# Regrouping the column blocks of the first adaLN and FFN1 pre-products, with the startup loads of `cc` and `vecs` moved to another DMA queue

A Trainium2 kernel in Tile, reviewed for correctness before it was run.

## The reference

~~~python
import jax, jax.numpy as jnp
from jax import lax
import numpy as np
D_MODEL = 2048
BATCH = 1
SEQ = 256
DEPTH = 1
GRID_W = 64
CTX_LEN = 256
HEAD_DIM = 128
MIX_WIDTH = D_MODEL
ATT_HEADS = MIX_WIDTH // 2 // HEAD_DIM
KV_HEADS = ATT_HEADS // 4
GROUP = ATT_HEADS // KV_HEADS
M_HEADS = (MIX_WIDTH - ATT_HEADS * HEAD_DIM) // HEAD_DIM
ATT_Q_W = ATT_HEADS * HEAD_DIM
KV_W = KV_HEADS * HEAD_DIM
M_W = M_HEADS * HEAD_DIM
N_GATES = 4 * M_HEADS
PROJ_WIDTH = ATT_Q_W + 2 * KV_W + 4 * M_W + N_GATES
SPLIT_POINTS = (ATT_Q_W, ATT_Q_W + KV_W, ATT_Q_W + 2 * KV_W, ATT_Q_W + 2 * KV_W + 2 * M_W,
                ATT_Q_W + 2 * KV_W + 3 * M_W, ATT_Q_W + 2 * KV_W + 4 * M_W)
AXIS_DIM = HEAD_DIM // 2
ROPE_THETA = 10000.0
Q_BLOCK = 128
MLSTM_CHUNK = 64
CONV_K = 5
D_FF = 256 * ((8 * D_MODEL // 3 + 255) // 256)
N_MOD = 9
RMS_EPS = 1e-6
kernel_name = 'hybrid_gqa_mlstm_macaron_dit_layer'
def rms_norm(x, g):
    xf = x.astype(jnp.float32)
    y = xf * lax.rsqrt(jnp.mean(xf * xf, axis=-1, keepdims=True) + RMS_EPS)
    return (y * g.astype(jnp.float32)).astype(x.dtype)
def adaln(x, g, mod, i):
    return rms_norm(x, g) * (1 + mod[:, i + 1, None, :]) + mod[:, i, None, :]
def half_step_ffn(x, mod, i, g, w_up, w_down):
    h = adaln(x, g, mod, i)
    a, b = jnp.split(h @ w_up, 2, axis=-1)
    return x + 0.5 * mod[:, i + 2, None, :] * ((jax.nn.silu(a) * b) @ w_down)
def axial_rope_tables(rows):
    row = jnp.repeat(jnp.arange(rows), GRID_W).astype(jnp.float32)
    col = jnp.tile(jnp.arange(GRID_W), rows).astype(jnp.float32)
    inv = jnp.power(ROPE_THETA, -jnp.arange(0, AXIS_DIM, 2, dtype=jnp.float32) / AXIS_DIM)
    ang_r = row[:, None] * inv[None, :]
    ang_c = col[:, None] * inv[None, :]
    return (jnp.cos(ang_r), jnp.sin(ang_r), jnp.cos(ang_c), jnp.sin(ang_c))
def rotate_half(x, cos, sin):
    x1, x2 = jnp.split(x, 2, axis=-1)
    c, s = cos[:, None, :], sin[:, None, :]
    return jnp.concatenate([x1 * c - x2 * s, x2 * c + x1 * s], axis=-1)
def apply_axial_rope(x, rope):
    cr, sr, cc, sc = rope
    xr, xcol = jnp.split(x.astype(jnp.float32), 2, axis=-1)
    return jnp.concatenate([rotate_half(xr, cr, sr), rotate_half(xcol, cc, sc)], axis=-1).astype(x.dtype)
def short_conv(x, w, b):
    y = lax.conv_general_dilated(x, w[:, None, :].astype(x.dtype), window_strides=(1,),
                                 padding=[(CONV_K // 2, CONV_K // 2)],
                                 dimension_numbers=('NWC', 'WIO', 'NWC'),
                                 feature_group_count=x.shape[-1])
    return y + b
def mixer_projections(h, w_in, q_gain, k_gain, conv_w, conv_b, gate_b, rope):
    B, T, _ = h.shape
    aq, ak, av, mqk, mv, mo, gt = jnp.split(h @ w_in, SPLIT_POINTS, axis=-1)
    aq = rms_norm(aq.reshape(B, T, ATT_HEADS, HEAD_DIM), q_gain)
    ak = rms_norm(ak.reshape(B, T, KV_HEADS, HEAD_DIM), k_gain)
    if rope is not None:
        aq = apply_axial_rope(aq, rope)
        ak = apply_axial_rope(ak, rope)
    av = av.reshape(B, T, KV_HEADS, HEAD_DIM)
    mq, mk = jnp.split(jax.nn.silu(short_conv(mqk, conv_w, conv_b)), 2, axis=-1)
    mq = mq.reshape(B, T, M_HEADS, HEAD_DIM)
    mk = mk.reshape(B, T, M_HEADS, HEAD_DIM) * HEAD_DIM ** -0.5
    mv = mv.reshape(B, T, M_HEADS, HEAD_DIM)
    mo = jax.nn.sigmoid(mo)
    gt = (gt.astype(jnp.float32) + gate_b.astype(jnp.float32)).reshape(B, T, 4, M_HEADS)
    ig_f = gt[:, :, 0]
    lf_f = jax.nn.log_sigmoid(gt[:, :, 1])
    ig_b = gt[:, :, 2]
    lf_b = jax.nn.log_sigmoid(gt[:, :, 3])
    return (aq, ak, av), (mq, mk, mv, mo, ig_f, lf_f, ig_b, lf_b)
def attend(q, k, v):
    s = jnp.einsum('bqhgd,bkhd->bhgqk', q, k, preferred_element_type=jnp.float32) * HEAD_DIM ** -0.5
    p = jax.nn.softmax(s, axis=-1).astype(v.dtype)
    return jnp.einsum('bhgqk,bkhd->bqhgd', p, v)
def latent_attention(q, k_all, v_all):
    B, T = q.shape[:2]
    qb = q.reshape(B, T // Q_BLOCK, Q_BLOCK, KV_HEADS, GROUP, HEAD_DIM).swapaxes(0, 1)
    out = lax.map(lambda blk: attend(blk, k_all, v_all), qb)
    return out.swapaxes(0, 1).reshape(B, T, ATT_Q_W)
def mlstm_chunk(carry, inp):
    C0, n0, m0 = carry
    q, k, v, ig, lf = inp
    L = q.shape[2]
    b = jnp.cumsum(lf, axis=-1)
    lower = jnp.tril(jnp.ones((L, L), dtype=bool))
    d_log = jnp.where(lower, b[..., :, None] - b[..., None, :] + ig[..., None, :], -jnp.inf)
    inter = b + m0[..., None]
    m = jnp.maximum(inter, jnp.max(d_log, axis=-1))
    s = jnp.einsum('bhld,bhsd->bhls', q, k) * jnp.exp(d_log - m[..., None])
    a = jnp.exp(inter - m)
    num = jnp.einsum('bhls,bhsd->bhld', s, v) + a[..., None] * jnp.einsum('bhld,bhde->bhle', q, C0)
    den = jnp.abs(jnp.sum(s, axis=-1) + a * jnp.einsum('bhld,bhd->bhl', q, n0))
    h = num / jnp.maximum(den, jnp.exp(-m))[..., None]
    g = b[..., -1:] - b + ig
    total = b[..., -1] + m0
    m_new = jnp.maximum(total, jnp.max(g, axis=-1))
    wg = jnp.exp(g - m_new[..., None])
    decay = jnp.exp(total - m_new)
    C_new = decay[..., None, None] * C0 + jnp.einsum('bhs,bhsd,bhse->bhde', wg, k, v)
    n_new = decay[..., None] * n0 + jnp.einsum('bhs,bhsd->bhd', wg, k)
    return (C_new, n_new, m_new), h
def mlstm_scan(q, k, v, ig, lf, state):
    B, T, H, d = q.shape
    nc = T // MLSTM_CHUNK
    def chunks(a):
        a = a.astype(jnp.float32).reshape((B, nc, MLSTM_CHUNK) + a.shape[2:])
        return jnp.moveaxis(jnp.moveaxis(a, 3, 2), 1, 0)
    state, h = lax.scan(mlstm_chunk, state, (chunks(q), chunks(k), chunks(v), chunks(ig), chunks(lf)))
    h = jnp.moveaxis(jnp.moveaxis(h, 0, 1), 2, 3).reshape(B, T, H, d)
    return h, state
def mlstm_bidir(q, k, v, ig_f, lf_f, ig_b, lf_b, s_f, s_b):
    h_f, s_f = mlstm_scan(q, k, v, ig_f, lf_f, s_f)
    flip = lambda a: jnp.flip(a, axis=1)
    h_b, s_b = mlstm_scan(flip(q), flip(k), flip(v), flip(ig_b), flip(lf_b), s_b)
    return (h_f + flip(h_b)).astype(q.dtype), s_f, s_b
def mixer_output(att, hm, mo, m_gain, w_out):
    B, T = att.shape[:2]
    hm = rms_norm(hm, m_gain.reshape(M_HEADS, HEAD_DIM)) * mo.reshape(B, T, M_HEADS, HEAD_DIM)
    return jnp.concatenate([att.reshape(B, T, ATT_Q_W), hm.reshape(B, T, M_W)], axis=-1) @ w_out
def setup_inputs(seed: int = 0) -> dict:
    key = jax.random.key(seed)
    ks = jax.random.split(key, 20)
    D = D_MODEL
    nrm = lambda k, shape, scale: jax.random.normal(k, shape, jnp.float32) * scale
    f_bias = jnp.linspace(3.0, 6.0, M_HEADS, dtype=jnp.float32)
    gate_sel = jnp.array([0.0, 1.0, 0.0, 1.0], jnp.float32)
    gate_b = (nrm(ks[16], (DEPTH, 4, M_HEADS), 0.1)
              + gate_sel[None, :, None] * f_bias[None, None, :]).reshape(DEPTH, N_GATES)
    return {
        'x': nrm(ks[0], (BATCH, SEQ, D), 1.0),
        'c': nrm(ks[1], (BATCH, D), 1.0),
        'ctx': nrm(ks[2], (BATCH, CTX_LEN, D), 1.0),
        'c_ctx': nrm(ks[3], (D,), 1.0),
        'w_mod': nrm(ks[4], (DEPTH, D, N_MOD * D), 0.5 * D ** -0.5),
        'b_mod': nrm(ks[5], (DEPTH, N_MOD * D), 0.02),
        'g_norm': 1.0 + nrm(ks[6], (DEPTH, 3, D), 0.02),
        'w_ffn1_up': nrm(ks[7], (DEPTH, D, 2 * D_FF), D ** -0.5),
        'w_ffn1_down': nrm(ks[8], (DEPTH, D_FF, D), D_FF ** -0.5),
        'w_ffn2_up': nrm(ks[9], (DEPTH, D, 2 * D_FF), D ** -0.5),
        'w_ffn2_down': nrm(ks[10], (DEPTH, D_FF, D), D_FF ** -0.5),
        'w_in': nrm(ks[11], (DEPTH, D, PROJ_WIDTH), D ** -0.5),
        'q_gain': 1.0 + nrm(ks[12], (DEPTH, HEAD_DIM), 0.02),
        'k_gain': 1.0 + nrm(ks[13], (DEPTH, HEAD_DIM), 0.02),
        'conv_w': nrm(ks[14], (DEPTH, CONV_K, 2 * M_W), CONV_K ** -0.5),
        'conv_b': nrm(ks[15], (DEPTH, 2 * M_W), 0.02),
        'gate_b': gate_b,
        'm_gain': 1.0 + nrm(ks[17], (DEPTH, M_W), 0.02),
        'w_out': nrm(ks[18], (DEPTH, MIX_WIDTH, D), MIX_WIDTH ** -0.5),
        'g_final': 1.0 + nrm(ks[19], (D,), 0.02),
    }
def reference(x, c, ctx, c_ctx, w_mod, b_mod, g_norm, w_ffn1_up, w_ffn1_down, w_ffn2_up, w_ffn2_down,
              w_in, q_gain, k_gain, conv_w, conv_b, gate_b, m_gain, w_out, g_final):
    B, T, _ = x.shape
    ROWS = T // GRID_W
    rope = axial_rope_tables(ROWS)
    silu_c = jax.nn.silu(c)
    silu_cc = jax.nn.silu(c_ctx)[None, :]
    zero_state = (jnp.zeros((B, M_HEADS, HEAD_DIM, HEAD_DIM), jnp.float32),
                  jnp.zeros((B, M_HEADS, HEAD_DIM), jnp.float32),
                  jnp.zeros((B, M_HEADS), jnp.float32))
    xl, xc = x, ctx
    for l in range(DEPTH):
        mod_l = (silu_c @ w_mod[l] + b_mod[l]).reshape(B, N_MOD, D_MODEL)
        mod_c = (silu_cc @ w_mod[l] + b_mod[l]).reshape(1, N_MOD, D_MODEL)
        xl = half_step_ffn(xl, mod_l, 0, g_norm[l, 0], w_ffn1_up[l], w_ffn1_down[l])
        xc = half_step_ffn(xc, mod_c, 0, g_norm[l, 0], w_ffn1_up[l], w_ffn1_down[l])
        hl = adaln(xl, g_norm[l, 1], mod_l, 3)
        hc = adaln(xc, g_norm[l, 1], mod_c, 3)
        mix = (w_in[l], q_gain[l], k_gain[l], conv_w[l], conv_b[l], gate_b[l])
        (aq_l, ak_l, av_l), m_l = mixer_projections(hl, *mix, rope)
        (aq_c, ak_c, av_c), m_c = mixer_projections(hc, *mix, None)
        hm_c, st_f, st_b = mlstm_bidir(*m_c[:3], *m_c[4:], zero_state, zero_state)
        hm_l, _, _ = mlstm_bidir(*m_l[:3], *m_l[4:], st_f, st_b)
        att_l = latent_attention(aq_l, jnp.concatenate([ak_c, ak_l], axis=1),
                                 jnp.concatenate([av_c, av_l], axis=1))
        xl = xl + mod_l[:, 5, None, :] * mixer_output(att_l, hm_l, m_l[3], m_gain[l], w_out[l])
        xl = half_step_ffn(xl, mod_l, 6, g_norm[l, 2], w_ffn2_up[l], w_ffn2_down[l])
        if l + 1 < DEPTH:
            Bc, Tc = aq_c.shape[:2]
            att_c = attend(aq_c.reshape(Bc, Tc, KV_HEADS, GROUP, HEAD_DIM), ak_c, av_c)
            xc = xc + mod_c[:, 5, None, :] * mixer_output(att_c, hm_c, m_c[3], m_gain[l], w_out[l])
            xc = half_step_ffn(xc, mod_c, 6, g_norm[l, 2], w_ffn2_up[l], w_ffn2_down[l])
    return rms_norm(xl, g_final)
_drawn_inputs = setup_inputs
def setup_inputs(seed=0):
    import zlib
    import numpy as np
    out = dict(_drawn_inputs(seed))
    spreads = {}
    factors = {'b_mod': 3.204,
     'g_norm': 8.0,
     'q_gain': 8.0,
     'k_gain': 8.0,
     'conv_b': 64.0,
     'm_gain': 64.0,
     'g_final': 8.395,
     'conv_w': 4.446}
    for name, (base, spread) in spreads.items():
        noise = np.random.default_rng([zlib.crc32(name.encode()), seed]).standard_normal(out[name].shape)
        drawn = base * np.exp(spread * noise) if base else spread * noise
        out[name] = __import__('jax').numpy.asarray(drawn.astype(out[name].dtype))
    for name, factor in factors.items():
        out[name] = (out[name] * factor).astype(out[name].dtype)
    return out
~~~

## The kernel before

This version passed the check below.

Parts that the change does not touch are left out, as marked.

~~~python
from contextlib import ExitStack
import numpy as np
import concourse.bass as bass
import concourse.tile as tile
from concourse import mybir
from concourse._compat import with_exitstack
F32 = mybir.dt.float32
F32R = mybir.dt.float32r
BF16 = mybir.dt.bfloat16
FP8 = mybir.dt.float8e5
AF = mybir.ActivationFunctionType
ALU = mybir.AluOpType
AX = mybir.AxisListType
PSUM = bass.MemoryType.PSUM
DRAM = bass.MemoryType.DRAM
P = 128
D = 2048
KT = D // P
T = 256
HD = 128
NH = 8
NKV = 2
GRID_W = 64
D_FF = 256 * ((8 * D // 3 + 255) // 256)
NF = D_FF // P
NPRE = 3
WAIT = 3
N_IDLE = 4
PACE = (4, 2), (12, 13), (19, 19), (27, 28), (35, 37), (41, 44), (49, 51), (56, 54), (62, 61), (67, 70), (70, 76), (71, 85), (76, 96)
PACE += (83, 102), (87, 109), (91, 118), (94, 130), (97, 144), (101, 152), (107, 163), (110, 170), (128, 181)
BLOCKS2 = tuple((k, k + 4) for k in range(0, 16, 4))
BLOCKS = ((0, 1), (1, 2)) + tuple((k, k + 2) for k in range(2, 16, 2))
FB = 4
CB = 512
NCB = D // CB
EPS = 1e-6
ISQ = HD ** -0.5
CTX, LAT = 0, 1
PAIRS = (((0, 0), (0, 1), (1, 1)), ((0, 0), (1, 0), (1, 1)))
AQ0, AK0, AV0, MQ0, MK0, MV0, MO0, GT0 = 0, 1024, 1280, 1536, 2560, 3584, 4608, 5632
@with_exitstack
def tile_layer(ctx: ExitStack, tc: tile.TileContext, I: dict, out: bass.AP):
    nc = tc.nc
    pool = lambda **k: tc.tile_pool(**k)
    cst = ctx.enter_context(pool(name="cst", bufs=1))
    wp = ctx.enter_context(pool(name="wp", bufs=2))
    sm = ctx.enter_context(pool(name="sm", bufs=2))
    banks = ExitStack()
    ps = {"mm": banks.enter_context(pool(name="ps", bufs=6, space=PSUM)), "tr": banks.enter_context(pool(name="pt", bufs=2, space=PSUM))}
    dr = ctx.enter_context(pool(name="dr", bufs=1, space=DRAM))
    edge = ctx.enter_context(pool(name="edge", bufs=1, side="right"))
    edge.tile([P, 56], F32, name="edge")
    def bank():
        return ps["mm"].tile([P, 512], F32, tag="mm", name="mm")
    def tbank():
        return ps["tr"].tile([P, 512], F32, tag="tr", name="tr")
    class Pinned:
        def __init__(self, engine):
            self.engine = engine
        def __getattr__(self, name):
            def issue(*a, **k):
                ins = getattr(self.engine, name)(*a, **k)
                tc.keep_in_program_order(ins)
                return ins
            return issue
    vector, tensor, scalar = [nc.vector], [nc.tensor], [nc.scalar]
    ident = cst.tile([P, P], F32, name="ident")
    ones = cst.tile([P, P], F32, name="ones")
    mhalf = cst.tile([P, 16], F32, name="mhalf")
    nc.gpsimd.memset(ones, 1.0)
    nc.gpsimd.memset(mhalf, -0.5)
# ... lines 72 to 75 left out
    vecs = cst.tile([P, 9 * KT + 3 * KT + 16 * 5 + 16 + NH], F32, name="vecs")
    bmT = vecs[:, 0:144].rearrange("p (c k) -> p c k", c=9)
    gnT = vecs[:, 144:192].rearrange("p (c k) -> p c k", c=3)
    cwT = vecs[:, 192:272].rearrange("p (m j) -> p m j", j=5)
    cbT = vecs[:, 272:288]
    mgT = vecs[:, 288:296]
    def raw_tile(n=2048):
        t = wp.tile([P, 2048], F32, tag="raw", name="raw", bufs=3)
        return t if n == 2048 else t[:, :n]
    def split(raw, n=2048):
        half = n // 2
        parts = []
        for h in range(2):
            hi = wp.tile([P, 1024], F32R, tag="hi", name="hi", bufs=4)[:, :half]
            lo = wp.tile([P, 1024], F32R, tag="lo", name="lo", bufs=4)[:, :half]
# ... lines 91 to 94 left out
        def at(w):
            h, o = divmod(w.start, half)
            return tuple(x[:, o : o + w.stop - w.start] for x in parts[h])
        return at
    beside = {"load": iter(()), "part": iter(())}
# ... lines 100 to 116 left out
            else:
                early.append((o, sl, mh, False, False))
                late.append((o, sh, ml, False, last))
        return early + late
    def products_by_triple(ps):
        return [m for o, sh, sl, mh, ml, first, last in ps for m in ((o, sh, mh, first, False), (o, sh, ml, False, False), (o, sl, mh, False, last))]
    def issue(ms, skip=False):
        for o, st_, mv, first, last in ms:
            tensor[0].matmul(o, st_, mv, start=first, stop=last, skip_group_check=skip)
    def in_parts(ms, n):
        assert len(ms) % n == 0
        for i in range(n):
            yield ms[i * len(ms) // n : (i + 1) * len(ms) // n]
    def rsqrt_mean(ss, n, width=1):
        r = sm.tile([P, 16], F32, tag="rstd", name="rstd", bufs=4)[:, :width]
        nc.gpsimd.tensor_scalar(r, ss, 1.0 / n, EPS, op0=ALU.mult, op1=ALU.add)
        nc.gpsimd.tensor_tensor(r, r, mhalf[:, :width], op=ALU.pow)
        return r
    def sumsq(dst, x, n=512):
        junk = sm.tile([P, 512], BF16, tag="junk", name="junk", bufs=1)
        scalar[0].activation(junk[:, :n], x, AF.Square, accum_out=dst)
    def normalised(x, ss4, act=False):
        s1 = sm.tile([P, 1], F32, tag="s1", name="s1")
        nc.vector.tensor_reduce(s1, ss4, axis=AX.X, op=ALU.add)
        r = rsqrt_mean(s1, D)
        if act:
            nc.scalar.activation(x, x, AF.Copy, scale=r)
        else:
            nc.vector.tensor_scalar(x, x, r, None, op0=ALU.mult)
    def sumsq4(x):
        ss4 = sm.tile([P, 4], F32, tag="ss4", name="ss4", bufs=4)
        for cb in range(NCB):
            sumsq(ss4[:, cb : cb + 1], x[:, cb * CB : (cb + 1) * CB])
        return ss4
    class Conditions:
        def __init__(self, half, load, at):
            self.half, self.load, self.at = half, load, at
    sm.tile([P, 16], F32, name="smpad", bufs=1)
    cc = sm.tile([32, P], F32, tag="gr", name="cc")
    tc.keep_in_program_order(nc.sync.dma_start(cc, I["cc"]))
    nc.scalar.activation(cc, cc, AF.Silu)
    SC = cst.tile([P, 3, 2, KT], F32, name="SC")
    SH = cst.tile([P, 3, 2, KT], F32, name="SH")
    cst.tile([P, 40], F32, name="cstpad")
    mod_rows = {i: dr.tile([2, D], F32, name=f"mod{i}") for i in (2, 5, 8)}
    mT = cst.tile([P, 9, 2, KT, 2], F32, name="mT")
    ccd = dr.tile([2, D], F32, name="ccd")
    def conditions(cB, h0, h1, seqs=(CTX, LAT)):
        for s in seqs:
            nc.sync.dma_start(cB[s], ccd[s, h0 * 1024 : h1 * 1024].partition_broadcast(P))
    def mod_half(raw, cB, junk, i, seqs, kt, h):
        for s in seqs:
            ins = nc.vector.scalar_tensor_tensor(junk() if junk else raw, raw, 1.0, cB[s], op0=ALU.mult, op1=ALU.mult, accum_out=mT[:, i, s, kt, h : h + 1], **({"saturate": False} if junk else {}))
            tc.keep_in_program_order(ins)
    def mod_sum(dst, i, s, kk):
        nc.vector.tensor_tensor(dst, mT[:, i, s, kk, 0], mT[:, i, s, kk, 1], op=ALU.add)
        nc.vector.tensor_tensor(dst, dst, bmT[:, i, kk], op=ALU.add)
    def scale_of(n, s, kk):
        vector[0].scalar_tensor_tensor(SC[:, n, s, kk], SC[:, n, s, kk], 1.0, gnT[:, n, kk], op0=ALU.add, op1=ALU.mult)
    def mod_items(items, load, raws, n_raws, cB, junk, pace, half=None):
        waits = 0
        done = 0
        late, ahead = [], []
        def step():
            if late and late[0][0] <= done:
                mod_rows_out(*late.pop(0)[1:])
        def fetch(i, kt, h):
            raw = raws()
            load(raw, I["w_mt"][i - 2, kt, :, h * 1024 : (h + 1) * 1024])
            ahead.append(raw)
        for item in items[:n_raws]:
            fetch(*item)
        for n, (i, kt, h) in enumerate(items):
            if cB.half(h) != half:
                half = cB.half(h)
                cB.load(half)
                waits += WAIT
            while done < np.interp(n, *zip((0, 0), *pace)) + waits:
                done += 1
# ... lines 196 to 201 left out
            left[i] -= 1
            if not left[i]:
                late += [(done + 2, i, s, v) for s, v in mod_end(i, seqs)]
        while late:
# ... lines 206 to 210 left out
    class Beside:
        def __init__(self, sp, i0, i1, tiles, pace):
            self.cB = sp.tile([P, 1024], F32, name="cBl", bufs=1)
# ... lines 214 to 235 left out
        def finish(self, n):
# ... lines 237 to 239 left out
            left[i] -= 1
            if not left[i]:
                self.late += [(self.done + 2, i, s, v) for s, v in mod_end(i, (LAT,))]
        def close(self, limit):
# ... lines 244 to 248 left out
        def steps(self):
            half = None
            while self.n < len(self.items) or self.due or self.late:
                while self.n < len(self.items):
                    h = self.items[self.n][2]
                    if h != half:
                        half = h
                        conditions({LAT: self.cB}, h, h + 1, (LAT,))
                        self.waits += WAIT
                    if self.n not in self.slots or self.done < np.interp(self.n, *zip((0, 0), *self.pace)) + self.waits:
                        break
                    self.one()
# ... lines 261 to 267 left out
    def pin(ins):
        tc.keep_in_program_order(ins)
    def mod_end(i, seqs):
        n, q = divmod(i, 3)
        cols = []
        for s in seqs:
            dst = (SH, SC)[q][:, n, s, :] if q < 2 else sm.tile([P, KT], F32, tag="gv", name="gv")
# ... lines 275 to 280 left out
    def mod_rows_out(i, s, v):
        pg = tbank()
        tc.keep_in_program_order(nc.tensor.transpose(pg[:KT, :P], v, ident))
        gr = sm.tile([KT, P], F32, tag="gr", name="gr")
        nc.vector.tensor_copy(gr, pg[:KT, :P])
        nc.sync.dma_start(mod_rows[i][s, :].rearrange("(k p) -> k p", p=P), gr)
    def gate_bc(gp, i, s, cb, bufs=2):
        g = gp.tile([P, CB], F32, tag="gate", name="gate", bufs=bufs)
# ... lines 289 to 300 left out
    def affine_split(src, n, pairs, hh, hl):
        h = scratch[-1].tile([P, 2, 256], F32, tag="h", name="h", bufs=2)
# ... lines 303 to 321 left out
    def products(n_ffn, pre, k0, k1, hhi, hlo, early=False, both=False, middle=False):
        n = (k1 - k0) * P
        most = min(2 * NPRE, 2048 // n // 2 * 2)
        def load(u0):
            nu = min(most, 2 * NPRE - u0)
            raw = raw_tile(n * nu)
            o = (2 * NPRE * k0 * P + u0 * n) * P
            tc.keep_in_program_order(nc.sync.dma_start(raw, I[f"w_pre{n_ffn}"][o : o + n * nu * P].rearrange("(p c) -> p c", p=P)))
            return raw, nu
        ahead = [load(0)]
# ... lines 332 to 340 left out
        for u0 in range(0, 2 * NPRE, most):
            raw, nu = ahead.pop(0)
            if u0 or not early:
                wt = split(raw, n * nu)
            if u0 + most < 2 * NPRE and not ahead:
                ahead.append(load(u0 + most))
            for u in range(nu):
# ... lines 348 to 356 left out
    x1d = dr.tile([T, D], F32, name="x1d")
    x2d = dr.tile([T, D], F32, name="x2d")
    hcm = pool(name="hp", bufs=1, side="right")
    hpool = hcm.__enter__()
    hhi = hpool.tile([P, KT, 512], F32R, tag="hh", name="hhi")
    hlo = hpool.tile([P, KT, 512], F32R, tag="hl", name="hlo")
    pre = [[bank(), bank()] for _ in range(NPRE)]
    with pool(name="st", bufs=1) as st:
        scratch.append(st)
        cP = st.tile([P, KT, 32], F32, name="cP")
        nc.gpsimd.memset(cP, 0.0)
        pc = tbank()
        nc.tensor.transpose(pc[:, :32], cc, ident[:32, :32])
        nc.vector.tensor_copy(cP[:, :, 0:2], pc[:, :32].rearrange("p (s k) -> p k s", s=2))
        xs0 = {}
        vector[0], tensor[0] = Pinned(nc.vector), Pinned(nc.tensor)
        cB = st.tile([P, 2, D], F32, name="cB")
        junk = st.tile([P, 1024], BF16, name="junkv")
        onesr = st.tile([32, P], F32R, name="onesr")
        vector[0].tensor_copy(onesr, ones[:32, :])
        cc2 = [st.tile([32, P], F32R, name=f"cc{x}") for x in "hl"]
        nc.scalar.activation(cc2[0], cc, AF.Copy)
        vector[0].tensor_tensor(cc2[1], cc, cc2[0].bitcast(F32), op=ALU.subtract)
        def diagonals(s):
            ms = []
            for x, tag in ((0, "hi"), (1, "lo")):
                for h in range(2):
                    m = wp.tile([P, 1024], F32R, tag=tag, name=tag, bufs=4)[:32]
# ... lines 385 to 393 left out
        def spread(s, ms):
            bs = [pre[q // 2][q % 2] for q in range(4)]
            for x, h, m in ms:
                for q in range(2):
                    tensor[0].matmul(bs[2 * h + q], onesr, m[:, q * CB : (q + 1) * CB], start=not x, stop=x == 1, skip_group_check=True)
            return [lambda q=q: scalar[0].activation(cB[:, s, q * CB : (q + 1) * CB], bs[q], AF.Copy) for q in range(4)]
        def squares(s, t):
            ss4 = sm.tile([P, 4], F32, tag="ss4", name="ss4", bufs=4)
# ... lines 402 to 408 left out
        def factor(ss4):
            s1 = sm.tile([P, 1], F32, tag="s1", name="s1")
            vector[0].tensor_reduce(s1, ss4, axis=AX.X, op=ALU.add)
            r = sm.tile([P, 16], F32, tag="rstd", name="rstd", bufs=4)[:, :1]
# ... lines 413 to 436 left out
        ready = []
        def mod_unit():
            if ready:
                return ready.pop(0)
            raw = st.tile([P, 2048], F32, tag="mraw", name="mraw", bufs=4)
            tc.keep_in_program_order(nc.sync.dma_start(raw, I["w_m0"][next(unit)]))
            return raw
        def mod_sums(i, k0, k1, last=iter(())):
            n = (k1 - k0) * P
            nk = 2048 // n
            b = tbank()[:, :n]
            for g in range(KT // nk):
                if g == KT // nk - 1:
                    steps(last)
                raw = mod_unit()
                for j in range(nk):
                    k = nk * g + j
                    q = 32 * (j % 4)
                    tensor[0].matmul(
                        b[q : q + 32, :], cP[:, k, :], raw[:, j * n : (j + 1) * n], start=k < 4, stop=k >= KT - 4, tile_position=(0, q), skip_group_check=True
                    )
                yield
            row = st.tile([P, 256], F32, tag="row", name="row", bufs=3)[:, :n]
            scalar[0].activation(row, b, AF.Copy)
            turns.append((i, k0, k1, row))
        def biased(i, k0, k1):
            dst = (SH, SC)[i][:, 0, :, k0:k1]
            vector[0].tensor_tensor(dst, dst, bmT[:, i, k0:k1].unsqueeze(1).to_broadcast([P, 2, k1 - k0]), op=ALU.add)
        def mod_turned():
            for i, k0, k1, row in turns:
                p2 = tbank()[:, : (k1 - k0) * P]
                for j in range(k1 - k0):
                    tensor[0].transpose(p2[:, j * P : (j + 1) * P], row[:, j * P : (j + 1) * P], ident)
                vector[0].tensor_reduce(
                    (SH, SC)[i][:, 0, :, k0:k1], p2.rearrange("p (k j x) -> p x k j", j=4, x=32)[:, 0:2], axis=AX.X, op=ALU.add
                )
                biased(i, k0, k1)
            turns.clear()
        turns = []
        tc.keep_in_program_order(nc.sync.dma_start(vecs, I["vecs"]))
        ready += [mod_unit(), mod_unit()]
        for s in (CTX, LAT):
            for t in range(2):
                x = xs0[s, t] = st.tile([P, D], F32, name=f"xs{s}{t}")
                tc.keep_in_program_order(nc.sync.dma_start(x, xsrc[s][t * P : (t + 1) * P, :]))
        prods = products(1, pre, 0, 1, hhi, hlo, True)
        scalar[0] = Pinned(nc.scalar)
        for copy in spread(CTX, diagonals(CTX)):
            copy()
        drain(mod_sums(0, 0, 1))
        drain(mod_sums(1, 0, 1))
        ms = diagonals(LAT)
        ss = squares(CTX, 0)
        mod_turned()
        for s in (CTX, LAT):
            scale_of(0, s, slice(0, 1))
        copies = spread(LAT, ms)
        def idle(n):
            for _ in range(n):
                tensor[0].matmul(pre[2][0], onesr, ms[-1][2][:, :CB], start=True, stop=True, skip_group_check=True)
        r = factor(ss)
        for n, (s, t) in enumerate(((CTX, 1), (LAT, 0), (LAT, 1))):
            ss = squares(s, t)
            if n != 1:
                copies[n]()
                copies[n + 1]()
            last, r = r, factor(ss)
            first_columns(*divmod(n, 2), last)
            idle(N_IDLE if n < 2 else 0)
        first_columns(LAT, 1, r)
        steps(prods)
        h0 = st.tile([P, 2, 256], F32, tag="h", name="h", bufs=2)
        hs = [slice(s * 256, (s + 1) * 256) for s in (CTX, LAT)]
        cols = [(SC[:, 0, s, 0:1], SH[:, 0, s, 0:1]) for s in (CTX, LAT)]
        for s in (CTX, LAT):
            scalar[0].activation(hhi[:, 0, hs[s]], first_tb[:, hs[s]], AF.Identity, scale=cols[s][0], bias=cols[s][1])
        scalar[0].activation(h0[:, CTX], first_tb[:, hs[CTX]], AF.Identity, scale=cols[CTX][0], bias=cols[CTX][1])
        vector[0].tensor_scalar(h0[:, LAT], first_tb[:, hs[LAT]], *cols[LAT], op0=ALU.mult, op1=ALU.add)
        vector[0].tensor_tensor(hlo[:, 0], h0.rearrange("p s c -> p (s c)"), hhi[:, 0].bitcast(F32), op=ALU.subtract)
        others(2)
        for k0, k1 in BLOCKS[1:]:
            kk = slice(k0, k1)
            following = products(1, pre, k0, k1, hhi, hlo, middle=True)
            if k1 - k0 == 2:
                raw = mod_unit()
            for i in range(2):
                for _ in mod_sums(i, k0 if i else k1 - 1, k1, following if i else iter(())):
                    steps(prods, 3 - (k1 - k0))
                if rest:
                    others(2, True)
                if not i and k1 - k0 == 2:
                    for s in (CTX, LAT):
                        vector[0].scalar_tensor_tensor(
                            junk.bitcast(FP8), raw, 1.0, cB[:, s, :], op0=ALU.mult, op1=ALU.mult, accum_out=SH[:, 0, s, k0 : k0 + 1], saturate=False
                        )
                    biased(0, k0, k0 + 1)
            if k0 != 2:
                steps(following)
            mod_turned()
            if k0 != 2:
                steps(prods)
            for s in (CTX, LAT):
                scale_of(0, s, kk)
            if k0 == 2:
                steps(following)
                steps(prods)
            if k1 - k0 == 1:
                tb = tbank()
                for s in (CTX, LAT):
                    for t in range(2):
                        x_turned(k0, s, t, tb)
                x_scaled(k0, tb)
            else:
                for s in (CTX, LAT):
                    drain(to_hT([xs0[s, 0], xs0[s, 1]], 0, s, hhi, hlo, 256 * s, range(k0, k1)))
            drain(prods)
            prods = following
            if k0 == 2:
                scalar[0] = nc.scalar
            if k1 == KT:
                nc.sync.dma_start(ccd.rearrange("s (k p) -> (s k) p", p=P), cc)
        drain(prods)
        vector[0], tensor[0] = nc.vector, nc.tensor
    hidd = [dr.tile([P, 4, FB, P], F32, name=f"hid{n}") for n in range(NF // FB)]
    NB = NF // FB
    fmcm = pool(name="fm", bufs=1, side="right")
    fm = fmcm.__enter__()
    ftcm = pool(name="ft", bufs=1, side="right")
    ft = ftcm.__enter__()
    def form(tag, name):
        sp = ft if tag == "t" else fm
        return [sp.tile([P, 2, 8, P], F32R, tag=f"{tag}{x}", name=f"{name}{x}") for x in "hl"]
    def hid_load(n, raw):
        nc.sync.dma_start(raw, hidd[n].rearrange("p t j c -> p (t j c)"))
    def pinned(ins):
        tc.keep_in_program_order(ins)
    def split_to(dst, src):
        if len(src.shape) == 3:
            dst = dst.rearrange("p a (s c) -> p a s c", s=2)
        pinned(nc.scalar.activation(dst[:, 0], src, AF.Copy))
        pinned(nc.vector.tensor_tensor(dst[:, 1], src, dst[:, 0].bitcast(F32), op=ALU.subtract))
    def quarters(raw):
        v = raw.rearrange("p (s t c) -> p s t c", s=2, t=2)
        return [v[:, :, t, :] for t in range(2)]
    def hid_slot(tag):
        return [x.rearrange("p s k c -> p (s k c)") for x in form(tag, "hid")]
    chcm = pool(name="ch", bufs=1)
    chp = chcm.__enter__()
    chain_ = [chp.tile([P, 2048], F32, name=f"chain{c}") for c in range(2)]
    accum = lambda dst, src: nc.gpsimd.dma_start(dst, src, accum_op=ALU.add)
    with pool(name="f1u", bufs=1) as f1u:
        junk8 = sm.tile([P, 512], BF16, tag="junk", name="junk8", bufs=1).bitcast(FP8)
        cBh = f1u.tile([P, 2, 1024], F32, name="cBh")
        def sraw():
            return f1u.tile([P, 1024], F32, tag="sraw", name="sraw", bufs=2)
        def ca_tile():
            return f1u.tile([P, CB], F32, tag="ca", name="ca", bufs=2)
# ... lines 594 to 662 left out
        def turned():
            if not turn:
                return
            n, t, ca = turn.pop(0)
# ... lines 667 to 669 left out
            def staged():
                stg = chp.tile([P, CB], F32, tag="stg", name="stg")
# ... lines 672 to 679 left out
        def c12_tile():
            return f1u.tile([P, CB], F32, tag="c12", name="c12", bufs=2)
        def quad(n, after=lambda step: None):
            X, Y, Z = {}, {}, {}
# ... lines 684 to 690 left out
            def kept(s):
                cy[s] = f1u.tile([P, CB], F32, tag="cy", name="cy", bufs=2)
# ... lines 693 to 734 left out
            for m, (a, src, dst, fresh, then, use) in enumerate(order):
                if fresh:
                    dst.update({s: bank() for s in range(2)})
                for q in range(2):
# ... lines 739 to 742 left out
                    for s in range(2):
                        ks = [(j, 4 * q + j) for j in range(4)]
                        issue(products_in_order([(dst[s], a[0][:, s, k, :], a[1][:, s, k, :], *wt(slice(j * CB, (j + 1) * CB)), fresh and k == 0, k == 7) for j, k in ks]), True)
                        if q and use:
                            use(s)
                        elif not s:
                            turned()
        halves = [cBh[:, q, :] for q in range(2)]
# ... lines 751 to 764 left out
        def last_steps(step):
            if step not in (6, 7, 8, 9):
                steps(side)
            if step == 6:
# ... lines 769 to 787 left out
    acc = f1.tile([P, 4, D], F32, name="acc", bufs=1)
    ss1 = {}
    col = lambda t, cb: acc[:, t, cb * CB : (cb + 1) * CB]
    sums = [hpool.tile([P, 4, 2, 1024], F32R, tag=g, name=f"sums{g}") for g in ("hh", "hl")]
    place = {g: sums[q // 4][:, q % 4] for q, g in enumerate(("a11", "a12", "n1", "s4", "s2", "s3", "a22"))}
    def two(name):
        return f1.tile([P, 2, CB], F32, tag="two", name=name)
# ... lines 795 to 803 left out
    def last_split(h):
        if not hid10:
            hid10.extend(hid_slot("s"))
        w = slice(h * 1024, (h + 1) * 1024)
# ... lines 808 to 834 left out
    LAST = [(CTX, cb) for cb in (1, 3, 0, 2)] + [(LAT, cb) for cb in (2, 0, 3, 1)]
# ... lines 836 to 843 left out
    NP = (NB - 1) // 2
    def pair(p):
# ... lines 846 to 893 left out
        GATES = {0: 0, 1: 2, 4: 1, 5: 3, 11: 0, 12: 2}
# ... lines 895 to 905 left out
        for m, (g, src, dst, fresh, then, use) in enumerate(order):
            a = place0[m] if p == 0 and m < 2 else place[g]
            for c in range(2):
# ... lines 909 to 929 left out
                for s in range(2):
                    if fresh:
                        dst[c, s] = tbank() if c and dst is not X else bank()
                    for j in range(FB):
                        k = slice((FB * s + j) * P, (FB * s + j + 1) * P)
# ... lines 935 to 943 left out
    hhi = hpool.tile([P, KT, 512], F32R, tag="hh", name="hhi")
    hlo = hpool.tile([P, KT, 512], F32R, tag="hl", name="hlo")
    def adaln(s):
        r = sm.tile([P, 16], F32, tag="rstd", name="rstd", bufs=4)[:, :2]
# ... lines 948 to 959 left out
    def last1():
        norm = iter(())
        kept = {}
        for s in (CTX, LAT):
            for i, (_, cb) in [(i, x) for i, x in enumerate(LAST) if x[0] == s]:
# ... lines 965 to 971 left out
                for t in range(2 * s, 2 * s + 2):
# ... lines 973 to 975 left out
                    y = chp.tile([P, CB], F32, tag="stg", name="y")
# ... lines 977 to 980 left out
                    if n == 0 and t == 2 * s:
                        ss1[s] = sm.tile([P, 16], F32, tag="rstd", name="ss8", bufs=4)[:, :8]
# ... lines 983 to 1013 left out
    with ExitStack() as mx:
        m1cm = pool(name="m1", bufs=2)
        m1 = m1cm.__enter__()
        one = lambda shape, name, dt=F32, tag="": m1.tile(shape, dt, name=name, bufs=1, tag=tag or name)
# ... lines 1018 to 1039 left out
        N_EARLY, N_MIXER = 62, 109
        early2 = one([P, 2, 1024], "early2", tag="mqT")
        tiles = [(mm.tile([P, 1024], F32, name="sr0"), 128)] + [(mm2.tile([P, 1024], F32, name=f"sr{j}"), N_MIXER) for j in (1, 2)]
# ... lines 1043 to 1057 left out
        negMd = dr.tile([NH, 2, T], F32, name="negMd")
        def gates():
# ... lines 1060 to 1089 left out
            MT = m1.tile([NH, 2, 2, P], F32, tag="A", name="MT")
            for d in range(2):
# ... lines 1092 to 1103 left out
                m3 = sm.tile([NH, 1], F32, tag="m3", name="m3")
# ... lines 1105 to 1108 left out
            negM = m1.tile([NH, 2, T], F32, tag="nM", name="negM")
# ... lines 1110 to 1139 left out
        def conv(b, ch, ns):
            y = m1.tile([P, 512], F32, tag="cy", name="cy", bufs=3)[:, : ns * T]
# ... lines 1142 to 1150 left out
        def state(h, kTc):
# ... lines 1152 to 1154 left out
            kn = m1.tile([P, 2, P], F32, tag="kn", name="kn", bufs=1)
            nc.scalar.activation(kn, tb[:, :256].rearrange("p (t d) -> p t d", t=2), AF.Copy)
            vw = m1.tile([P, 2, 2, 130], F32, tag="E", name="vw")
# ... lines 1158 to 1194 left out
        def latents():
            held = {}
            for h in range(NH + 1):
                if h < NH:
                    while ready[0] <= h:
                        yield
                    nM = m1.tile([P, 2, T], F32, tag="nM", name="nM")
# ... lines 1202 to 1207 left out
                    E = m1.tile([P, 2, 3, P], F32, tag="E", name="E")
                    A = m1.tile([P, 2, T], F32, tag="A", name="A")
# ... lines 1210 to 1234 left out
                if h:
                    E, A = held.pop(h - 1)
# ... lines 1237 to 1239 left out
        def heads_out(h, t, E, A):
# ... lines 1241 to 1248 left out
            den = sm.tile([P, 2], F32, tag="den", name="den", bufs=4)
# ... lines 1250 to 1256 left out
        for h in range(NH):
            b = bank()[:, :T]
            for n, _ in enumerate(channels("w_mq", h, T, b)):
                if (h, n) in ((0, 3), (1, 2)):
                    steps(st)
                if n % 2 and (h, n) not in ((1, 1), (1, 3)):
                    steps(lat)
            y = conv(b, h, 1)
            nc.scalar.activation(mqT[:, h, :], y, AF.Silu)
            ready[0] = h + 1
        rope = m1.tile([P, 2, 2, P], F32, tag="cy", name="rope", bufs=3)
# ... lines 1268 to 1283 left out
        def head_norm(b, nh, w, rt_t):
            b3 = b.rearrange("p (h d) -> p h d", d=HD)
            sq = m1.tile([P, 512], F32, tag="cy", name="sq", bufs=3)[:, : nh * HD]
            nc.scalar.activation(sq, b, AF.Square)
            ss = sm.tile([P, 4], F32, tag="hss", name="hss")[:, :nh]
# ... lines 1289 to 1298 left out
            xn = m1.tile([P, 512], F32, tag="cy", name="xn", bufs=3)[:, : nh * HD]
# ... lines 1300 to 1336 left out
        def queries(c):
            if not c:
                return [x[:, 0:4, :T] for x in (hhi, hlo)]
            if not q1:
                q1.append(one([P, 2, 4, T], "q1", F32R, tag="mqT"))
            return [q1[0][:, x] for x in range(2)]
# ... lines 1343 to 1369 left out
        def attention(kv, apart=False):
            items = [(t, g) for t in range(2) for g in range(4)]
            pr, pT, o = {}, {}, {}
            for i in range(len(items) + 2):
                if i < len(items):
# ... lines 1375 to 1378 left out
                    nm = sm.tile([P, 1], F32, tag="nm", name="nm")
                    nc.vector.tensor_reduce(nm, b, axis=AX.X, op=ALU.max)
                    nc.vector.tensor_scalar(nm, nm, -ISQ, None, op0=ALU.mult)
                    p = m1.tile([P, 512], F32, tag="E", name="pr")
                    sd = sm.tile([P, 1], F32, tag="sd", name="sd")
# ... lines 1384 to 1389 left out
                if 0 <= i - 1 < len(items):
# ... lines 1391 to 1394 left out
                    pT[i - 1] = m1.tile([P, 512], F32, tag="A", name="pT")
# ... lines 1396 to 1413 left out
        def mlstm_out(c):
            for t in range(2):
                xc = hm[:, t, c * 512 : (c + 1) * 512]
                x3 = xc.rearrange("p (h d) -> p h d", d=HD)
                sq = m1.tile([P, 512], F32, tag="cy", name="msq", bufs=3)
                nc.scalar.activation(sq, xc, AF.Square)
                ss = sm.tile([P, 4], F32, tag="hss", name="mss")
# ... lines 1421 to 1426 left out
        def mlstm_cat(c):
            for t in range(2):
# ... lines 1429 to 1432 left out
                cxs[c, t] = m1.tile([P, 512], F32, tag="nM", name="cx")
# ... lines 1434 to 1473 left out
        x2 = [x2p.tile([P, D], F32, name=f"x2{t}") for t in range(2)]
        xTcm = pool(name="xT", bufs=1, side="right")
        xTp = xTcm.__enter__()
        x2T = xTp.tile([P, KT, T], F32, name="x2T")
        rB = x2p.tile([P, T], F32, name="rB")
# ... lines 1479 to 1481 left out
        chi2 = m2p.tile([P, KT, T], F32R, name="cathi", bufs=1)
        clo2 = m2p.tile([P, KT, T], F32R, name="catlo", bufs=1)
# ... lines 1484 to 1487 left out
        ss2 = [sm.tile([P, 4], F32, tag="ss4", name="ss4", bufs=4) for _ in range(2)]
# ... lines 1489 to 1503 left out
        def residual(cb, bs):
            c = slice(cb * CB, (cb + 1) * CB)
            g5 = gate_bc(m2p, 5, LAT, cb, 1)
            for t in range(2):
                y = m2p.tile([P, CB], F32, tag="cx", name="yo")
# ... lines 1509 to 1535 left out
        h2hi = f2.tile([P, KT, T + 64], F32R, name="h2hi", bufs=1)[:, :, : T + 2]
        h2lo = f2.tile([P, KT, T + 64], F32R, name="h2lo", bufs=1)[:, :, : T + 2]
# ... lines 1538 to 1576 left out
        def factor():
            tb = tbank()
            for t in range(2):
                s1 = sm.tile([P, 1], F32, tag="s1", name="s1")
                nc.vector.tensor_reduce(s1, ss2[t], axis=AX.X, op=ALU.add)
                r = rsqrt_mean(s1, D)
                rr = m2p.tile([P, P], F32, tag="cx", name="rr")
# ... lines 1584 to 1586 left out
        for q in range(NCB):
            if q:
                prods = products(2, pre, 4 * q, 4 * q + 4, h2hi, h2lo)
                steps(prods)
            if not q:
                weave(prods, xT)
                drain(xT)
# ... lines 1594 to 1597 left out
    with f2x:
        def hid_tiles():
            return [f2.tile([P, FB, T], F32R, tag=g, name=g, bufs=3) for g in ("hid2h", "hid2l")]
        def sab_tile():
            return scratch[-1].tile([P, CB], F32, tag="sab", name="sab", bufs=2)
# ... lines 1603 to 1606 left out
        def tail(pab, f, hids):
            sh = sm.tile([P, 2], F32, tag="den", name="shift", bufs=4)
# ... lines 1609 to 1640 left out
        f2b.tile([P, CB], F32, tag="cy", name="cy", bufs=1)
        f2b.tile([P, CB], F32, tag="ca", name="ca")
        f2b.tile([P, CB], F32, tag="ca", name="ca")
        f3 = ctx.enter_context(pool(name="f3", bufs=1, side="right"))
        acc2 = f3.tile([P, 2, D], F32, name="acc2")
        sets = [[f3.tile([P, 2048], F32, tag=f"{g}{q}", name=f"chain2{g}{q}") for q in range(2)] for g in "cr"]
        LAST = NF // FB - 1
        QUADS = range(2, LAST + 1)
# ... lines 1649 to 1669 left out
        N_RAW = 5
# ... lines 1671 to 1673 left out
        def ask(queue, n=1):
            for _ in range(n):
# ... lines 1676 to 1680 left out
                r = {0: f2r, N_RAW - 1: f2b}[slot].tile([P, 2048], F32, tag=f"raw{slot}", name="raw", bufs=1) if slot in (0, N_RAW - 1) else raw_tile()
# ... lines 1682 to 1695 left out
        forms2 = {g: f3.tile([P, 2, 8, P], F32R, tag=f"f{i}", name=f"{g}f") for i, g in enumerate(("n1", "s4", "s2"))}
# ... lines 1697 to 1732 left out
        def turned():
            if not turn or turn[0][0] > clock[0]:
                return
            _, n, t, sa, sign = turn[0]
            if n >= 3 and n - 3 not in summed:
                return
            turn.pop(0)
            if n not in hids:
                hids[n] = hid_tiles()
            tb = tbank()
# ... lines 1743 to 1753 left out
        def ca_tile():
            return f2b.tile([P, CB], F32, tag="ca", name="ca")
        def quad(n):
# ... lines 1757 to 1766 left out
            def kept():
                g["y"] = f2b.tile([P, CB], F32, tag="cy", name="cy", bufs=1)
# ... lines 1769 to 1806 left out
            for m, (a, src, dst, fresh, then, use) in enumerate(order):
                for q in range(2):
                    if q == 0 and fresh:
                        B[dst] = psx.tile([P, 512], F32, tag=dst, name=dst)
                    wt = split(src(q)) if src else next_split(nc.gpsimd)
                    if then:
                        then(q)
                    if m == 0 and q and not first:
                        ask(nc.gpsimd, 2)
                    ks = [(j, 4 * q + j) for j in range(4)]
# ... lines 1817 to 1895 left out
        def before_final():
            late["g8"] = f3.tile([P, D], F32, tag="c0", name="g8")
            late["gf"] = f3.tile([P, D], F32, tag="c1", name="gf")
# ... lines 1899 to 1931 left out
        for _ in down(LAST - 1):
            clock[0] += 2
            turned()
        assert not turn and next(plain_units, None) is None and len(loaded) == NCB
        def last2():
            parts = []
            for cb in range(NCB):
# ... lines 1939 to 1942 left out
                hi = f3.tile([P, 2048], F32R, tag=("f0", "f2")[cb], name=f"hi{cb}")
                lo = f3.tile([P, 2048], F32R, tag=("f1", "r0")[cb], name=f"lo{cb}")
# ... lines 1945 to 1950 left out
            def ended(t, ss):
                s1 = sm.tile([P, 1], F32, tag="s1", name="s1")
                pin(nc.vector.tensor_reduce(s1, ss, axis=AX.X, op=ALU.add))
                r = sm.tile([P, 16], F32, tag="rstd", name="rstd", bufs=4)[:, :1]
                pin(nc.vector.tensor_scalar(r, s1, 1.0 / D, EPS, op0=ALU.mult, op1=ALU.add))
                nc.gpsimd.tensor_tensor(r, r, mhalf[:, :1], op=ALU.pow)
                for cb in (0, 2, 1, 3):
# ... lines 1958 to 1965 left out
                    nc.sync.dma_start(out[t * P : (t + 1) * P, c], a)
                    if not t and not cb:
                        yield
            sss = [sm.tile([P, 4], F32, tag="ss4", name="ss4", bufs=4) for _ in range(2)]
# ... lines 1970 to 1985 left out
def _rope_tables():
# ... lines 1987 to 1989 left out
    col = np.tile(np.arange(GRID_W), rows).astype(np.float32)
# ... lines 1991 to 1994 left out
def _laid_out(a):
    asc = np.ascontiguousarray
    part = lambda v: v.reshape(-1, P).T
    m = {
        "x": asc(a["x"][0]),
        "ctx": asc(a["ctx"][0]),
        "cc": asc(np.concatenate([a["c_ctx"].reshape(KT, P), a["c"].reshape(KT, P)])),
        "b_mod": asc(a["b_mod"][0].reshape(9, D)),
        "gate_b": asc(a["gate_b"][0]),
# ... lines 2004 to 2008 left out
    cw = a["conv_w"][0].T.reshape(16, P, 5).transpose(1, 0, 2).reshape(P, 80)
    m["vecs"] = asc(np.concatenate([part(a["b_mod"][0]), part(a["g_norm"][0]), cw, part(a["conv_b"][0]), part(a["m_gain"][0])], 1))
    wm = a["w_mod"][0].reshape(D, 9, D)
    def units(i, a_, b):
# ... lines 2013 to 2015 left out
    def block(k0, k1):
        still = [wm[:, 0, k0 * P : (k0 + 1) * P].T[None]] if k1 - k0 == 2 else []
        return still + [units(0, k1 - 1, k1), units(1, k0, k1)]
    m["w_m0"] = asc(np.concatenate([u for b in BLOCKS for u in block(*b)]))
    m["w_mt"] = asc(wm[:, 2:].reshape(D, 7, KT, P).transpose(1, 2, 3, 0))
    for n in "12":
# ... lines 2022 to 2029 left out
        loads = []
        for k0, k1 in BLOCKS if n == "1" else BLOCKS2:
            most = min(2 * NPRE, 2048 // ((k1 - k0) * P) // 2 * 2)
            loads += [pre[u : u + most, :, k0:k1].transpose(1, 0, 2, 3).ravel() for u in range(0, 2 * NPRE, most)]
# ... lines 2034 to 2051 left out
def kernel(**inputs):
# ... lines 2053 to 2056 left out
    I = {k[3:]: nc.dram_tensor(k, v.shape, mybir.dt.from_np(v.dtype), kind="ExternalInput").ap() for k, v in arrays.items()}
    out = nc.dram_tensor("out_0", (T, D), F32, kind="ExternalOutput").ap()
# ... lines 2059 to 2063 left out
~~~

## The change

The change lets the start-up phase reach two-column blocks one step earlier. After the single column 0, the blocks run (1,3), (3,5), … (13,15), and one single column, 15, is left for the end, where the tail after the last weights is shorter. The loop's special cases move with the new first and last blocks. The small loads of `cc` and `vecs` go to the scalar queue, so that the sync queue can start on the large modulation and activation loads at once.

~~~diff
--- before.py
+++ after.py
@@ -28,9 +28,9 @@
 N_IDLE = 4
 PACE = (4, 2), (12, 13), (19, 19), (27, 28), (35, 37), (41, 44), (49, 51), (56, 54), (62, 61), (67, 70), (70, 76), (71, 85), (76, 96)
 PACE += (83, 102), (87, 109), (91, 118), (94, 130), (97, 144), (101, 152), (107, 163), (110, 170), (128, 181)
 BLOCKS2 = tuple((k, k + 4) for k in range(0, 16, 4))
-BLOCKS = ((0, 1), (1, 2)) + tuple((k, k + 2) for k in range(2, 16, 2))
+BLOCKS = ((0, 1),) + tuple((k, k + 2) for k in range(1, 15, 2)) + ((15, 16),)
 FB = 4
 CB = 512
 NCB = D // CB
 EPS = 1e-6
@@ -152,9 +152,10 @@
         def __init__(self, half, load, at):
             self.half, self.load, self.at = half, load, at
     sm.tile([P, 16], F32, name="smpad", bufs=1)
     cc = sm.tile([32, P], F32, tag="gr", name="cc")
-    tc.keep_in_program_order(nc.sync.dma_start(cc, I["cc"]))
+    tc.keep_in_program_order(nc.scalar.dma_start(cc, I["cc"]))
+    tc.keep_in_program_order(nc.scalar.dma_start(vecs, I["vecs"]))
     nc.scalar.activation(cc, cc, AF.Silu)
     SC = cst.tile([P, 3, 2, KT], F32, name="SC")
     SH = cst.tile([P, 3, 2, KT], F32, name="SH")
     cst.tile([P, 40], F32, name="cstpad")
@@ -472,9 +473,8 @@
                 )
                 biased(i, k0, k1)
             turns.clear()
         turns = []
-        tc.keep_in_program_order(nc.sync.dma_start(vecs, I["vecs"]))
         ready += [mod_unit(), mod_unit()]
         for s in (CTX, LAT):
             for t in range(2):
                 x = xs0[s, t] = st.tile([P, D], F32, name=f"xs{s}{t}")
@@ -516,29 +516,29 @@
         others(2)
         for k0, k1 in BLOCKS[1:]:
             kk = slice(k0, k1)
             following = products(1, pre, k0, k1, hhi, hlo, middle=True)
-            if k1 - k0 == 2:
+            if k1 - k0 == 1:
                 raw = mod_unit()
             for i in range(2):
                 for _ in mod_sums(i, k0 if i else k1 - 1, k1, following if i else iter(())):
                     steps(prods, 3 - (k1 - k0))
                 if rest:
                     others(2, True)
-                if not i and k1 - k0 == 2:
+                if not i and k1 - k0 == 1:
                     for s in (CTX, LAT):
                         vector[0].scalar_tensor_tensor(
                             junk.bitcast(FP8), raw, 1.0, cB[:, s, :], op0=ALU.mult, op1=ALU.mult, accum_out=SH[:, 0, s, k0 : k0 + 1], saturate=False
                         )
                     biased(0, k0, k0 + 1)
-            if k0 != 2:
+            if k0 != 1:
                 steps(following)
             mod_turned()
-            if k0 != 2:
+            if k0 != 1:
                 steps(prods)
             for s in (CTX, LAT):
                 scale_of(0, s, kk)
-            if k0 == 2:
+            if k0 == 1:
                 steps(following)
                 steps(prods)
             if k1 - k0 == 1:
                 tb = tbank()
@@ -550,9 +550,9 @@
                 for s in (CTX, LAT):
                     drain(to_hT([xs0[s, 0], xs0[s, 1]], 0, s, hhi, hlo, 256 * s, range(k0, k1)))
             drain(prods)
             prods = following
-            if k0 == 2:
+            if k0 == 1:
                 scalar[0] = nc.scalar
             if k1 == KT:
                 nc.sync.dma_start(ccd.rearrange("s (k p) -> (s k) p", p=P), cc)
         drain(prods)
~~~

## The check

The check is the build for the chip, then a run in the instruction-level simulator with its race detector on. The run must end, and the outputs must be finite and agree with the reference within bounds. The ways it can end:

A. it passes
B. a data race: two accesses to the same memory (SBUF, PSUM or DRAM) that nothing orders, a PSUM bank conflict among them
C. a semaphore race: a wait that different increments can meet, or an increment or clear that is not ordered with a wait and can change what the wait sees
D. deadlock or hang: instructions wait on each other for ever, whether the build finds the cycle, the simulator stops, or the run times out
E. NaN or inf turns up in an output or on the way
F. wrong values: finite, but they differ from the reference by more than the check allows
G. a read of memory that was never written or still holds another tile's data, or an access out of bounds
H. the build refuses the kernel: no space, an operand or instruction that the hardware rules do not allow, or a check of the builder such as low-precision accumulation
I. the chip stops the program with an error

## The review, before the run

**Block cover.** `range(1, 15, 2)` gives (1,3) … (13,15). With (0,1) and (15,16), every column of KT = 16 appears once. `products` offsets by `2 * NPRE * k0 * P`, and the host builds `loads` from the same `BLOCKS`, so the FFN pre-weights stay aligned. `most` is 6 for n = 128 and for n = 256, and a raw tile needs at most 1536 columns.

**Moved DMAs.** `vecs` and `cc` each have one load, and their later readers are ordered by Tile's dependencies. Both are plain fp32 copies, legal on the scalar queue. They wait on nothing circular.

**Slots and banks.** `mraw` has four buffers. The last block holds `raw` while fetching two more units, which fits. `tbank` use in the one-column branch is as before, only at k0 = 15. `scalar[0] = nc.scalar` is now set after k0 = 1, which changes ordering freedom but not dependencies.

**Stream of `w_m0`, the place that deserves the least trust.** The host's `block` is unchanged: `still = [...] if k1 - k0 == 2 else []`, then `units(0, k1 - 1, k1)` and `units(1, k0, k1)`.
- A two-column block stores 1 + 1 + 2 = 4 units.
- A one-column block stores 1 + 1 = 2 units.

The kernel now fetches the extra `raw = mod_unit()` under `if k1 - k0 == 1`.
- A two-column block takes 1 unit for i = 0 (n = 128, nk = 16) and 2 units for i = 1 (n = 256, nk = 8), so 3.
- The final block takes 1 + 1 + 1 = 3.

In total the host stores 2 + 7·4 + 2 = 32 units and the kernel reads 2 + 7·3 + 3 = 26. There is no overrun. From (1,3) on, however, the stream is misread. Unit 2, the transposed `still` matrix of column 1, is used as `mod_sums(0, 2, 3)` weights. Unit 3, the shift weights of column 2, goes into `mod_sums(1, 1, 3)`. The values would be wrong even if every cell were written.

**Writers of `SH[:, 0, s, k]`.** For i = 0 the loop calls `mod_sums(i, k0 if i else k1 - 1, k1, …)`, so `mod_turned` writes only column k1−1. Column k0 of a pair was written by `accum_out=SH[:, 0, s, k0 : k0 + 1]`, and that is now guarded by `if not i and k1 - k0 == 1`.
- Columns 2, 4, … 14 get a value from `mod_turned`.
- Column 15 gets one from both paths, the later overwriting the earlier.
- Columns 1, 3, 5, … 13 get none, for both sequences. `biased(i, 2, 3)` touches only column 2 in the first pair.

No visible line clears `SH`. The later modulation items start at i = 2, so they never fill n = 0. `cst` opens first, so those bytes hold no earlier tile's data; they are the simulator's NaN fill.

**Consumer.** In block (1,3), `drain(to_hT(..., range(k0, k1)))` applies the column's scale and shift. Column 1 takes its shift from `SH[:, 0, s, 1]`, which nothing has written. `hhi` and `hlo` column 1 become NaN for all 512 tokens. The FFN1 products contract over that column, so `pre`, then x1, then the whole output follow.

**Symptom.** The root is a read of a never-written part of a tile whose other parts are written. An untouched cell reads as NaN, so non-finite values are the likelier first report. An explicit refusal of the read is the alternative. Plain wrong values would need a hidden clear of `SH`.

**Other risks.** No semaphore is hand-written. No new shape or dtype appears: `junk.bitcast(FP8)` still gives 2048 elements. `x_turned` and `x_scaled` at column 15 have hidden bodies but take k0 as an argument.

Chances: A 2%, B 1%, C 0%, D 2%, E 55%, F 9%, G 29%, H 2%, I 0%.
Forecast: E

## The result

The version read memory that it had not written, or went out of bounds.

~~~text
RuntimeError: Attempt to read data for sbuf tensor SH_90 (id: 12) accessed memory that's uninitialized
~~~

## The repair

A later version passed the same check. Against the failing version:

~~~diff
--- before.py
+++ after.py
@@ -511,26 +511,26 @@
         for s in (CTX, LAT):
             scalar[0].activation(hhi[:, 0, hs[s]], first_tb[:, hs[s]], AF.Identity, scale=cols[s][0], bias=cols[s][1])
         scalar[0].activation(h0[:, CTX], first_tb[:, hs[CTX]], AF.Identity, scale=cols[CTX][0], bias=cols[CTX][1])
         vector[0].tensor_scalar(h0[:, LAT], first_tb[:, hs[LAT]], *cols[LAT], op0=ALU.mult, op1=ALU.add)
         vector[0].tensor_tensor(hlo[:, 0], h0.rearrange("p s c -> p (s c)"), hhi[:, 0].bitcast(F32), op=ALU.subtract)
         others(2)
         for k0, k1 in BLOCKS[1:]:
             kk = slice(k0, k1)
             following = products(1, pre, k0, k1, hhi, hlo, middle=True)
-            if k1 - k0 == 1:
+            if k1 - k0 == 2:
                 raw = mod_unit()
             for i in range(2):
                 for _ in mod_sums(i, k0 if i else k1 - 1, k1, following if i else iter(())):
                     steps(prods, 3 - (k1 - k0))
                 if rest:
                     others(2, True)
-                if not i and k1 - k0 == 1:
+                if not i and k1 - k0 == 2:
                     for s in (CTX, LAT):
                         vector[0].scalar_tensor_tensor(
                             junk.bitcast(FP8), raw, 1.0, cB[:, s, :], op0=ALU.mult, op1=ALU.mult, accum_out=SH[:, 0, s, k0 : k0 + 1], saturate=False
                         )
                     biased(0, k0, k0 + 1)
             if k0 != 1:
                 steps(following)
             mod_turned()
             if k0 != 1:
~~~

## Which parts matter

Each of these was run through the same check:

- only the part of the repair at lines 520 to 520 (from `if k1 - k0 == 1:`) of the failing version: read memory that it had not written, or went out of bounds, as before

## Why

**The fault.** The change moves the one-column block from the front of the loop over `BLOCKS[1:]` to its end. The blocks are now (1,3), (3,5), … (13,15), (15,16). Two guards inside the loop were flipped along with it, from `if k1 - k0 == 2:` to `if k1 - k0 == 1:` and from `if not i and k1 - k0 == 2:` to `if not i and k1 - k0 == 1:`. They depend on a block's width, not on its place in the order, so they should have stayed.

For i = 0 the loop calls `mod_sums(i, k0 if i else k1 - 1, k1, ...)`. It queues only column k1−1 of the shift, and `mod_turned` writes only that column of `SH`. In a two-column block, column k0 has a different writer: the `scalar_tensor_tensor` with `accum_out=SH[:, 0, s, k0 : k0 + 1]`, followed by `biased(0, k0, k0 + 1)`. The flipped guard skips both in every pair. Columns 1, 3, … 13 of `SH[:, 0]` then have no writer for either sequence. Column 15 has two, the second overwriting the first.

**The order of events.**
- Column 0 is written before the loop by `mod_sums(0, 0, 1)` and `mod_turned()`.
- On the loop's first trip, block (1,3), `mod_turned` writes column 2 of the shift and columns 1 and 2 of the scale.
- `drain(to_hT(..., range(k0, k1)))` then scales and shifts columns 1 and 2.
- Column 1 of the shift was never written, and the simulator stops with "sbuf tensor SH_90 (id: 12) accessed memory that's uninitialized".

The bodies of `to_hT` and `affine_split` are left out, so the exact reading instruction is inferred. The tensor's name and the missing writer fit it.

**A second defect from the same flip.** The host still builds `still` under `if k1 - k0 == 2`, so `w_m0` holds 2 + 7·4 + 2 = 32 units. The failing kernel takes 2 + 7·3 + 3 = 26. From block (1,3) on, each fetch gets the wrong unit: the first, meant for the shift of column 2, gets the `still` matrix of column 1.

**The repair.** It turns both guards back to `== 2`.
- The first, at line 520, restores the fetch. Pairs take 1 + 1 + 2 = 4 units and the last block takes 2, which gives 32. Run alone, it failed as before, so this ending does not need the misread stream.
- The second restores the write of column k0 and its bias. Given the first, this is the line that removes the uninitialised read.

The second line alone is not run. By the printed code it would use `raw` in pairs, while the only fetch of that `raw` stayed under the one-column guard. The two lines belong together. Together they cure the fault: every shift column gets a computed value, and the version with both passed, values included.

**What has nothing to do with it.** The new `BLOCKS`, the loads of `cc` and `vecs` on the scalar queue, and the `k0 != 1` and `k0 == 1` tests all remain in the passing version. Those `k0` tests rightly follow the first two-column block, which was (2,4) and is now (1,3).

**Not settled.** No run shows what values the misaligned stream would give if `SH` were fully written.

## On a chip

Yes, by the code: the shift of columns 1, 3, … 13 would be whatever those SBUF bytes held, and the weight units from block (1,3) on would be misread, so FFN1 would compute from wrong inputs. Nothing shown suggests that the chip would report an error, and nothing shown says what the unwritten bytes would contain.

## The review in hindsight

The review found the cause. The step that decided it was listing the writers of `SH[:, 0, s, k]` per block and finding "Columns 1, 3, 5, … 13 get none, for both sequences." The unit count of 32 against 26 was right as well.

It then forecast E. The step that went wrong was "An untouched cell reads as NaN, so non-finite values are the likelier first report." That assumed that the unwritten cell is read quietly and noticed only later through its value. The message shows that the simulator refused the read itself as uninitialized; no NaN was reported.

The review's own finding was a read with no writer on any path. In order of events that read comes before every NaN made from it, so an explicit refusal deserved more than 29%.

## What to carry to other kernels

When blocks of different widths are reordered, sort each special case in the loop by what it depends on: a test on the first or last trip follows the new order, but a test on width must stay with the width. For every column of a result, list which instruction writes it in each kind of block, and count the units that the host packs against the units that the kernel fetches. If a cell has no writer, this simulator may refuse the read itself, as it did here, before any NaN shows further on.
